# A change to a kernel

A Trainium2 kernel in Tile for eight cores. Each change is traced through the code before it is run; then its result is given, and at the end why.

## The inputs

From the reference program:

~~~python
D_MODEL = 1024
BATCH = 1
SEQ = 256
DEPTH = 2
GRID_W = 64
CTX_LEN = 256
EPS = 1e-6
ROPE_THETA = 10000.0
NEG = -1e30
HEAD_DIM = 64
BLOCK = 128
WINDOW = 128
FOURIER_DIM = D_MODEL // 2
FOURIER_GROUPS = 4
FOURIER_GROUP_DIM = FOURIER_DIM // FOURIER_GROUPS
WIN_HEADS = (D_MODEL // 2) // HEAD_DIM
WIN_KV_HEADS = WIN_HEADS // 4
MIX_IN_DIM = FOURIER_DIM + (WIN_HEADS + 2 * WIN_KV_HEADS) * HEAD_DIM
DIFF_HEADS = D_MODEL // (2 * HEAD_DIM)
FFN_DIM = 2816
N_EXPERTS = 8
TOP_K = 2
EXPERT_DIM = 7 * D_MODEL // 2
kernel_name = "hybrid_fourier_window_diffattn_moe_dit"
_drawn_inputs = setup_float32
def setup_float32(seed: int = 0) -> dict:
    key = jax.random.key(0)
    ks = jax.random.split(key, 20)
    n_even = (DEPTH + 1) // 2
    n_odd = DEPTH // 2
    f32 = jnp.float32
    def w(k, shape, fan_in, gain=1.0):
        return jax.random.normal(k, shape, f32) * (gain * fan_in ** -0.5)
    return {
        "x": jax.random.normal(ks[0], (BATCH, SEQ, D_MODEL), f32),
        "c": jax.random.normal(ks[1], (BATCH, D_MODEL), f32),
        "ctx": jax.random.normal(ks[2], (BATCH, CTX_LEN, D_MODEL), f32),
        "c_ctx": jax.random.normal(ks[3], (D_MODEL,), f32),
        "ada_w": w(ks[4], (DEPTH, D_MODEL, 6 * D_MODEL), D_MODEL, 0.5),
        "ada_b": 0.01 * jax.random.normal(ks[5], (DEPTH, 6 * D_MODEL), f32),
        "norm_g": 1.0 + 0.01 * jax.random.normal(ks[6], (DEPTH, 4, D_MODEL), f32),
        "mix_in_w": w(ks[7], (n_even, D_MODEL, MIX_IN_DIM), D_MODEL),
        "mix_out_w": w(ks[8], (n_even, D_MODEL, D_MODEL), D_MODEL),
        "win_sink": 0.5 * jax.random.normal(ks[9], (n_even, WIN_HEADS), f32),
        "diff_qkv_w": w(ks[10], (n_odd, D_MODEL, 3 * D_MODEL), D_MODEL),
        "diff_out_w": w(ks[11], (n_odd, D_MODEL, D_MODEL), D_MODEL),
        "diff_lambda": 0.1 * jax.random.normal(ks[12], (n_odd, 4, HEAD_DIM), f32),
        "diff_subln_g": 1.0 + 0.01 * jax.random.normal(ks[13], (n_odd, 2 * HEAD_DIM), f32),
        "ffn_in_w": w(ks[14], (n_even, D_MODEL, 2 * FFN_DIM), D_MODEL),
        "ffn_out_w": w(ks[15], (n_even, FFN_DIM, D_MODEL), FFN_DIM),
        "router_w": w(ks[16], (n_odd, D_MODEL, N_EXPERTS), D_MODEL),
        "expert_in_w": w(ks[17], (n_odd, N_EXPERTS, D_MODEL, 2 * EXPERT_DIM), D_MODEL),
        "expert_out_w": w(ks[18], (n_odd, N_EXPERTS, EXPERT_DIM, D_MODEL), EXPERT_DIM),
    }
def setup_float32(seed=0):
    import zlib
    import numpy as np
    out = dict(_drawn_inputs(seed))
    spreads = {}
    factors = {'norm_g': 3.357, 'win_sink': 64.0, 'diff_subln_g': 26.904}
    for name, (base, spread) in spreads.items():
        noise = np.random.default_rng([zlib.crc32(name.encode()), seed]).standard_normal(out[name].shape)
        drawn = base * np.exp(spread * noise) if base else spread * noise
        out[name] = __import__('jax').numpy.asarray(drawn.astype(out[name].dtype))
    for name, factor in factors.items():
        out[name] = (out[name] * factor).astype(out[name].dtype)
    return out
def setup_inputs():
    return {k: jnp.asarray(v).astype(jnp.bfloat16) for k, v in setup_float32(0).items()}
~~~

## The kernel

This version passes the check below. Parts that the changes do not touch are left out, as marked.

~~~python
import math
import numpy as np
import ml_dtypes
from concourse import mybir
import concourse.bass as bass
BF = mybir.dt.bfloat16
F32 = mybir.dt.float32
U32 = mybir.dt.uint32
F16 = mybir.dt.float16
FR = mybir.dt.float32r
AF = mybir.ActivationFunctionType
ALU = mybir.AluOpType
AX = mybir.AxisListType
ALL8 = ("core_a", "core_b", "hbm")
EPS = 1e-6
LAM_INIT = 0.8 - 0.6 * math.exp(-0.3 * 1)
CAP = 128
def input_shard_spec():
    return {
        "ada_w": (None, None, ALL8),
        "ffn_out_w": (None, ALL8, None),
        "expert_in_w": (None, ALL8, None, None),
        "expert_out_w": (None, ALL8, None, None),
    }
def _consts():
    bf = ml_dtypes.bfloat16
    ident = np.eye(128, dtype=np.float32)
    i = np.arange(128)
    m0 = np.where(i[None, :] <= i[:, None], 0.0, -1e30)
    m1 = np.where(i[None, :] >= i[:, None], 0.0, -1e30)
    L = 256
    n = np.arange(L)
    ang = 2 * np.pi * ((n[:, None] * n[None, :]) % L) / L
    CL = (np.cos(ang) / 16.0).reshape(2, 128, L)
    SL = (-np.sin(ang) / 16.0).reshape(2, 128, L)
    U = (i[:, None] < i[None, :]).astype(np.float32)
    cb = np.concatenate([ident, U, CL[0], CL[1], SL[0], SL[1]], axis=1).astype(np.float16)
    d = np.arange(128)
    angd = 2 * np.pi * ((d[:, None] * d[None, :]) % 128) / 128
    CD = np.cos(angd) / math.sqrt(128.0)
    SD = np.sin(angd) / math.sqrt(128.0)
# ... lines 42 to 52 left out
    iota = np.tile(np.arange(256, dtype=np.float32)[None, :], (128, 1))
    cf = np.concatenate([cos, sin, iota], axis=1).astype(np.float32)
    sel = np.zeros((8, 128, 8), np.float32)
    for r in range(8):
        sel[r, :, r] = 1.0
    mk = np.concatenate([ident, m0, m1], axis=1).astype(bf)
    return cb, cd, cf, sel, mk
def kernel(tc, ins, outs):
    nc = tc.nc
    pid = nc.sync.partition_id()
    G8 = [list(range(8))]
    V, S, P, T, SP = nc.vector, nc.scalar, nc.gpsimd, nc.tensor, nc.sync
# ... lines 65 to 70 left out
    SYNC = mybir.DependencyInfo(mybir.DependencyClass.Sync, mybir.DependencyReason.DATA)
    with tc.sbuf_pool(name="pp", bufs=1) as pp, tc.sbuf_pool(name="big", bufs=1) as big, \
            tc.sbuf_pool(name="tmp", bufs=2) as tmp, tc.psum_pool(name="ps", bufs=1) as ps, \
            tc.manual_schedule(engines={mybir.EngineType.Activation, mybir.EngineType.SP, mybir.EngineType.Pool}):
        def bank(shape, dt, name):
            return ps.tile(shape, dt, name=name, tag="bank", bufs=8)
        def mm(out, lhsT, rhs, start=True, stop=True, **kw):
            return T.matmul(out, lhsT, rhs, start=start, stop=stop, **kw)
        gate = [None]
        def ld(out, in_):
            d = SP.dma_start(out=out, in_=in_)
            if gate[0] is not None:
                tc.add_manual_dep(d.ins, gate[0].ins.name, SYNC)
                gate[0] = None
            return d
        vec = pp.tile([96, 128], BF, name="vec")
        V.memset(vec[64:96, :], 0.0)
        mkt = pp.tile([128, 384], BF, name="mkt")
# ... lines 89 to 93 left out
        aw = [big.tile([128, 8, 768], BF, name=f"aw{l}", tag="aw") for l in range(2)]
        def load_ada(l):
            src = ins["ada_w"][l].rearrange("(k p) n -> p k n", p=128)
            for h in range(4):
                ld(aw[l][:, 2 * h:2 * h + 2, :], src[:, 2 * h:2 * h + 2, :])
        XX = big.tile([128, 8, 1024], BF, name="XX", tag="s01")
        X = XX[:, 0:4, :]
# ... lines 101 to 103 left out
        cb = pp.tile([128, 1280], F16, name="cb")
        ld(cb[:, 0:256], cb_d[:, 0:256])
        adab_r = pp.tile([96, 128], BF, name="adab_r")
        load_ada(0)
        ld(adab_r[:], ins["ada_b"].rearrange("l (v p) -> (l v) p", p=128))
        identb = mkt[:, 0:128]
        mask = [mkt[:, 128:256], mkt[:, 256:384]]
        ident = cb[:, 0:128]
        U = cb[:, 128:256]
        CL = [cb[:, 256:512], cb[:, 512:768]]
        SL = [cb[:, 768:1024], cb[:, 1024:1280]]
        wAC = big.tile([128, 8192], BF, name="wAC", tag="wAC")
        wm = wAC[:, 0:3584].rearrange("p (k n) -> p k n", k=8)
        wf2 = wAC[:, 4096:7168].rearrange("p (k n) -> p k n", k=3)
        wo1 = big.tile([128, 8, 1024], BF, name="wo1", tag="wo")
        wf1 = big.tile([128, 8, 704], BF, name="wf1", tag="wB")
        Xo = tmp.tile([64, 1024], BF, name="Xo", tag="pay", bufs=1)
        cf = pp.tile([128, 768], F32, name="cf")
        cosT, sinT, iota = cf[:, 0:256], cf[:, 256:512], cf[:, 512:768]
        cd = pp.tile([128, 128], F16, name="cd")
        sel = pp.tile([128, 8], F32, name="sel")
        sinkb = pp.tile([128, 8], BF, name="sinkb")
        lv = pp.tile([128, 4, 64], BF, name="lv")
        rw = pp.tile([128, 8, 8], BF, name="rw")
        pidh = pid // 2
        pidq = pid // 4
        def load_mixer():
            wsrc = ins["mix_in_w"][0].rearrange("(k p) n -> p k n", p=128)
            ld(wm[:, :, 0:64], wsrc[:, :, bass.ds(pid * 64 + 512, 64)])
# ... lines 133 to 141 left out
            ld(Xo[32:64, :], ins["ctx"][0, bass.ds(pid * 32, 32), :])
        def load_wo1():
            for h in range(2):
                for r in range(2):
                    ld(wo1[64 * h:64 * h + 64, 4 * r:4 * r + 4, :],
                       ins["mix_out_w"][0, 512 * h + 256 * r:512 * h + 256 * r + 256, :].rearrange("(r p) n -> p r n", p=64))
        def load_ffn():
            fsrc = ins["ffn_in_w"][0].rearrange("(k p) n -> p k n", p=128)
            for h in range(2):
                for u in range(2):
                    ld(wf1[:, 4 * h:4 * h + 4, 352 * u:352 * u + 352], fsrc[:, 4 * h:4 * h + 4, bass.ds(pid * 352 + 2816 * u, 352)])
            ld(wf2[:, 0:2, :], ins["ffn_out_w"][0, 0:256, :].rearrange("(k p) n -> p k n", p=128))
            ld(wf2[0:96, 2, :], ins["ffn_out_w"][0, 256:352, :])
        ones = pp.tile([128, 128], BF, name="ones")
        V.memset(ones[:], 1.0 / 1024.0)
        one1 = pp.tile([128, 128], BF, name="one1")
        V.memset(one1[:], 1.0)
        epsT = pp.tile([128, 1], F32, name="epsT")
        P.memset(epsT[:], EPS)
        eps16 = pp.tile([128, 1], F32, name="eps16")
# ... lines 162 to 164 left out
        for i in range(64):
            mm(warm[:], ones[:], one1[:])
        vT = pp.tile([128, 96], F32, name="vT")
        pv = bank([128, 96], BF, "pv")
        T.transpose(pv[:], vec[:], identb[0:96, 0:96])
        V.tensor_copy(vT[:], pv[:])
        cin = vT[:, 64:80]
        ce = pp.tile([128, 16], F32, name="ce")
        S.activation(ce[:], cin, AF.Exp, scale=-1.0)
        V.tensor_scalar(ce[:], ce[:], 1.0, None, ALU.add)
        V.reciprocal(ce[:], ce[:])
        V.tensor_tensor(ce[:], ce[:], cin, ALU.mult)
        cs = pp.tile([128, 8, 4], F16, name="cs")
        cev = ce[:].rearrange("p (s k) -> p k s", s=2)
        V.tensor_copy(cs[:, :, 0:2], cev)
        V.tensor_tensor(cs[:, :, 2:4], cev, cs[:, :, 0:2], ALU.subtract)
        gT = vT[:, 0:64].rearrange("p (l i k) -> p l i k", l=2, i=4)
        bT = pp.tile([128, 96], F32, name="bT")
        mods = []
        def ada(l):
            pa = bank([128, 6, 4], F32, "pa")
            for j in range(6):
                for k in range(8):
                    mm(pa[:, j, :], aw[l][:, k, 128 * j:128 * j + 128], cs[:, k, :], start=k == 0, stop=k == 7)
            am = pp.tile([128, 12], F32, name=f"am{l}")
            amv = am[:].rearrange("p (j s) -> p j s", s=2)
            V.tensor_copy(amv, pa[:, :, 0:2])
            lastam = V.tensor_tensor(amv, amv, pa[:, :, 2:4], ALU.add)
            gate[0] = lastam
            if l == 0:
                load_mixer()
                load_ada(1)
            else:
                load_wo1()
            if l == 0:
                pb = bank([128, 96], BF, "pb")
                T.transpose(pb[:], adab_r[:], identb[0:96, 0:96])
                V.tensor_copy(bT[:], pb[:])
            ag = pp.tile([128, 8, 12], F32, name=f"ag{l}")
            with tc.collective(replica_groups=G8, shared_outs=[ag[:]], sems=1) as cc:
                snd = cc.remote_dma_broadcast_einops(ag[:], am[:], remote_sem=cc.sems[0], repeat="R p f -> S p R f")
                cc.wait_inc(cc.sems[0], 16, acquire=[ag[:]])
            md = pp.tile([128, 48, 2], F32, name=f"md{l}")
            V.tensor_tensor(md[:], ag[:].rearrange("p r (j s) -> p (r j) s", s=2),
                            bT[:, 48 * l:48 * l + 48].unsqueeze(2).to_broadcast([128, 48, 2]), ALU.add)
            m = {}
            for nm, vi in (("sh1", 0), ("sh2", 3)):
                m[nm] = md[:, 8 * vi:8 * vi + 8, :]
            for nm, vi, gi in (("A1", 1, 0), ("A2", 4, 2)):
                t = pp.tile([128, 8, 2], F32, name=f"{nm}_{l}")
                V.scalar_tensor_tensor(t[:], md[:, 8 * vi:8 * vi + 8, :], 1.0,
                                       gT[:, l, gi, :].unsqueeze(2).to_broadcast([128, 8, 2]), ALU.add, ALU.mult)
                m[nm] = t[:]
            for nm, vi, gi in (("G1", 2, 1), ("G2", 5, 3)):
                t = pp.tile([128, 8, 2], F32, name=f"{nm}_{l}")
# ... lines 220 to 223 left out
        ss = pp.tile([128, 4], F32, name="ss")
        for i in range(4):
            if i % 2 == 0:
                j = tmp.tile([128, 1024], BF, name="junk_a", tag="rt", bufs=1)
                S.activation(j[:], X[:, i, :], AF.Square, accum_out=ss[:, i:i + 1])
            else:
                j = tmp.tile([128, 1024], BF, name="junk_v", tag="mt", bufs=1)
                V.scalar_tensor_tensor(j[:], X[:, i, :], 1.0, X[:, i, :], ALU.mult, ALU.mult, accum_out=ss[:, i:i + 1])
        rs0 = pp.tile([128, 4], F32, name="rs0")
        S.activation(rs0[:], ss[:], AF.Ln, bias=epsT[:], scale=1.0 / 1024.0)
        S.activation(rs0[:], rs0[:], AF.Exp, scale=-0.5)
        dgx = tmp.tile([128, 8, 128], F16, name="dgx", tag="pT", bufs=1)
        for i in range(4):
            if i < 3:
                V.tensor_scalar(dgx[:, i, :], ident, rs0[:, i:i + 1], None, ALU.mult)
            else:
                S.activation(dgx[:, i, :], ident, AF.Copy, scale=rs0[:, i:i + 1])
        rhi = pp.tile([128, 4], F16, name="rhi")
        V.tensor_copy(rhi[:], rs0[:])
        rlo = pp.tile([128, 4], F32, name="rlo")
# ... lines 244 to 250 left out
        hT = big.tile([128, 8, 512], FR, name="hT", tag="wi2")
        wmr = big.tile([128, 8, 448], FR, name="wmr", tag="wi1")
# ... lines 253 to 261 left out
        xT = pp.tile([128, 8, 64], F32, name="xT", tag="xT")
# ... lines 263 to 285 left out
        qT = tmp.tile([64, 512], FR, name="qT", tag="mt", bufs=1)
        kT = tmp.tile([64, 512], FR, name="kT", tag="rt", bufs=1)
        r1 = tmp.tile([128, 256], F32, name="r1", tag="r1", bufs=1)
        r2 = tmp.tile([128, 256], F32, name="r2", tag="r2", bufs=1)
# ... lines 290 to 295 left out
        fT = tmp.tile([128, 512], F16, name="fT", tag="fT", bufs=1)
        S.copy(fT[:], zf[:])
        vt = tmp.tile([128, 4, 64], F16, name="vt", tag="vt", bufs=1)
        S.copy(vt[:], zv[:])
        sk = pp.tile([128, 1], F32, name="sk")
        sj = pp.tile([128, 8], F32, name="sj")
        V.tensor_tensor(sj[:], sinkb[:], sel[:], ALU.mult)
        V.tensor_reduce(sk[:], sj[:], AX.X, ALU.add)
        sk8 = pp.tile([128, 1], F32, name="sk8")
        V.tensor_scalar(sk8[:], sk[:], 8.0, None, ALU.mult)
        ada(1)
        mx = pp.tile([128, 4], F32, name="mx")
        nm = pp.tile([128, 4], F32, name="nm")
        sm = pp.tile([128, 4], F32, name="sm")
        es = pp.tile([128, 4], F32, name="es")
        rl = pp.tile([128, 4], F32, name="rl")
        pex = []
        for t in range(4):
# ... lines 314 to 324 left out
            e = tmp.tile([128, 512], F16, name="pe", tag=f"pe{t}", bufs=1)
# ... lines 326 to 334 left out
        fs = tmp.tile([128, 4, 128], F16, name="fs", tag="fs", bufs=1)
# ... lines 336 to 347 left out
        pT = tmp.tile([128, 4, 256], F16, name="pT", tag="pT", bufs=1)
        pTc = tmp.tile([128, 2, 256], F16, name="pTc", tag="pTc", bufs=1)
# ... lines 350 to 353 left out
        for kk in range(4):
            mm(oa[64:128, 0:256], vt[:, (kk + 2) % 4, :], pT[:, kk, :], kk == 0, kk == 3)
        for kk in range(2):
            mm(oa[64:128, 256:512], vt[:, 2 + kk, :], pTc[:, kk, :], kk == 0, kk == 1)
        o1 = tmp.tile([128, 8, 64], F16, name="o1", tag="o1", bufs=1)
        S.copy(o1[0:64].rearrange("p r (s t) -> p s r t", s=2), oy[0:64, :].rearrange("p (s r t) -> p s r t", s=2, r=8))
        V.tensor_copy(o1[64:128].rearrange("p r (s t) -> p s r t", s=2), oa[64:128, :].rearrange("p (s r t) -> p s r t", s=2, r=8))
        def a2a(dst, src):
            with tc.collective(replica_groups=G8, shared_outs=[dst], sems=1) as cc:
                cc.remote_dma_broadcast_einops(dst, src, remote_sem=cc.sems[0], rearrange="R p S f -> S p R f")
                return cc.wait_inc(cc.sems[0], 16, acquire=[dst])
        def ag(dst, src, pat, **kw):
            with tc.collective(replica_groups=G8, shared_outs=[dst], sems=1) as cc:
                cc.remote_dma_broadcast_einops(dst, src, remote_sem=cc.sems[0], repeat=pat, **kw)
                return cc.wait_inc(cc.sems[0], 16, acquire=[dst])
        oR = tmp.tile([128, 8, 64], F16, name="oR", tag="oR", bufs=1)
        gate[0] = a2a(oR[:], o1[:])
        load_ffn()
        def stats(srcs, eps):
            sq = tmp.tile([128, 8, 2, 32], BF, name="sq", tag="sq", bufs=1)
            pm = bank([128, 2, 32], F32, "pm")
            r = tmp.tile([128, 2, 2, 32], F32, name="rr", tag="rr")
            for i, src in enumerate(srcs):
                S.activation(sq[:, :, i, :], src, AF.Square)
                for k in range(8):
                    mm(pm[:, i, :], ones[:], sq[:, k, i, :], k == 0, k == 7)
            for i in range(len(srcs)):
                S.activation(r[:, 0, i, :], pm[:, i, :], AF.Ln, bias=eps[:])
                S.activation(r[:, 1, i, :], r[:, 0, i, :], AF.Exp, scale=-0.5)
            return [r[:, 1, i, :].unsqueeze(1).to_broadcast([128, 8, 32]) for i in range(len(srcs))]
        def bc(ap, s_):
            return ap[:, :, s_:s_ + 1].to_broadcast([128, 8, 32])
        def half(ap, s_):
            return ap[:, :, 32 * s_:32 * s_ + 32]
        def resid(y, xold, Gm, xnew, ns, eps=None):
            t = tmp.tile([128, 2, 8, 32], F32, name="rt", tag="rt", bufs=1)
            rs = stats([half(y, i) for i in range(ns)], eps or epsT)
            for i in range(ns):
                V.tensor_tensor(t[:, i], half(y, i), bc(Gm, i), ALU.mult)
            for i in range(ns):
                V.tensor_tensor(t[:, i], t[:, i], rs[i], ALU.mult)
                V.tensor_tensor(half(xnew, i), t[:, i], half(xold, i), ALU.add)
        def modul(x, A, sh, h, ns):
            t = tmp.tile([128, 2, 8, 32], F32, name="mt", tag="mt", bufs=1)
            rs = stats([half(x, i) for i in range(ns)], epsT)
            for i in range(ns):
                V.tensor_tensor(t[:, i], half(x, i), bc(A, i), ALU.mult)
            for i in range(ns):
                V.tensor_tensor(t[:, i], t[:, i], rs[i], ALU.mult)
                V.tensor_tensor(half(h, i), t[:, i], bc(sh, i), ALU.add)
        def outproj(w, o, F, nm):
            y = bank([128, 8, F], F32, nm)
            for c in range(8):
                for r in range(8):
                    mm(y[:, c, :], w[:, r, 128 * c:128 * c + 128], o[:, r, :], r == 0, r == 7)
            return y
        y1 = outproj(wo1, oR, 64, "y1")
        x1 = pp.tile([128, 8, 64], F32, name="x1")
        resid(y1[:], xT[:], m0["G1"], x1[:], 2)
        h2 = tmp.tile([128, 8, 64], F16, name="h2", tag="h2", bufs=1)
        modul(x1[:], m0["A2"], m0["sh2"], h2[:], 2)
        wq = big.tile([128, 8, 640], BF, name="wq", tag="wq")
        wo2 = big.tile([128, 8, 1024], BF, name="wo2", tag="wo")
        isrc = ins["expert_in_w"][0, 0].rearrange("(k p) n -> p k n", p=128)
        osrc = ins["expert_out_w"][0, 0].rearrange("(f p) n -> p f n", p=128)
        wi = []
        wx = []
        def load_l1():
            qsrc = ins["diff_qkv_w"][0].rearrange("(k p) n -> p k n", p=128)
            for j in range(3):
                ld(wq[:, :, 128 * j:128 * j + 128], qsrc[:, :, bass.ds(pid * 128 + 1024 * j, 128)])
            for h in range(2):
                ld(wo2[:, 4 * h:4 * h + 4, :], ins["diff_out_w"][0, 512 * h:512 * h + 512, :].rearrange("(r p) n -> p r n", p=128))
            ld(lv[:], ins["diff_lambda"][0].partition_broadcast(128))
            ld(rw[:], ins["router_w"][0].rearrange("(k p) e -> p k e", p=128))
        def load_wi(g):
            t = big.tile([128, 8, 2, 512], BF, name=f"wi{g}", tag=("wi0", "wi1", "wi2", "aw", "wB", "wAC", "s01")[g])
            for h in range(2):
                for u in range(2):
                    ld(t[:, 4 * h:4 * h + 4, u, :], isrc[:, 4 * h:4 * h + 4, 3584 * u + 512 * g:3584 * u + 512 * g + 512])
            wi.append(t)
        def load_wx(a, n, tg):
            t = big.tile([128, 4 * n, 1024], BF, name=f"wx{a}", tag=tg)
            for i in range(n):
                ld(t[:, 4 * i:4 * i + 4, :], osrc[:, 4 * a + 4 * i:4 * a + 4 * i + 4, :])
                wx.append(t[:, 4 * i:4 * i + 4, :])
        hA = big.tile([128, 8, 8, 64], F16, name="hA", tag="s2")
        S.preload_act_table_set("silu_and_others")
        gate[0] = ag(hA[:], h2[:], "R p k t -> S p R k t")
        load_l1()
        load_wi(0)
        act = tmp.tile([128, 3, 512], F16, name="act", tag="act", bufs=1)
        for j in range(3):
            n = 128 if j < 2 else 96
            pg = bank([128, 512], F32, "pg")
            pu = bank([128, 512], F32, "pu")
            for k in range(8):
                mm(pg[0:n, :], wf1[:, k, 128 * j:128 * j + n], hA[:, :, k, :], k == 0, k == 7)
            for k in range(8):
                mm(pu[0:n, :], wf1[:, k, 352 + 128 * j:352 + 128 * j + n], hA[:, :, k, :], k == 0, k == 7)
            sg = tmp.tile([128, 512], F32, name="sg", tag="sg", bufs=2)
            S.activation(sg[0:n, :], pg[0:n, :], AF.Silu)
            V.scalar_tensor_tensor(act[0:n, j, :], sg[0:n, :], 1.0 / 16.0, pu[0:n, :], ALU.mult, ALU.mult)
        S.preload_act_table_set("natural_log_exp_and_others")
        YY = big.tile([128, 2, 4096], F16, name="YY", tag="s01")
        yP = YY[:, 0, :].rearrange("p (r k t) -> p r k t", r=8, k=8)
        yR = YY[:, 1, :].rearrange("p (r f) -> p r f", r=8)
        for c in range(8):
            py = bank([128, 512], F32, "py")
            for j in range(3):
                n = 128 if j < 2 else 96
                mm(py[:], wf2[0:n, j, 128 * c:128 * c + 128], act[0:n, j, :], j == 0, j == 2)
            if c % 2:
                S.copy(yP[:, :, c, :], py[:].rearrange("p (r t) -> p r t", r=8))
            else:
                V.tensor_copy(yP[:, :, c, :], py[:].rearrange("p (r t) -> p r t", r=8))
        gate[0] = a2a(yR, YY[:, 0, :].rearrange("p (r f) -> p r f", r=8))
        load_wi(1)
        for j in range(2):
            for h in range(2):
                src = wq[:, :, 128 * j:128 * j + 128].rearrange("p k (b h d) -> p k b h d", h=2, d=16)[:, :, :, 1 - h, :]
                dst = wq[:, :, 384 + 128 * j:512 + 128 * j].rearrange("p k (b h d) -> p k b h d", h=2, d=16)[:, :, :, h, :]
                P.tensor_copy(dst, src)
        m1 = mods[1]
        def sum8(nmx, F):
            y = bank([128, 8, F], F32, nmx)
            yv = y[:].rearrange("p k t -> p (k t)")
            for r in range(8):
                mm(yv, ident, yR[:, r, 0:8 * F], r == 0, r == 7)
            return y
        y2 = sum8("y2", 64)
        x2 = pp.tile([128, 8, 64], F32, name="x2", tag="xT")
        resid(y2[:], x1[:], m0["G2"], x2[:], 2, eps16)
        h3 = tmp.tile([128, 8, 64], F16, name="h3", tag="h2", bufs=1)
        modul(x2[:], m1["A1"], m1["sh1"], h3[:], 2)
        hB = big.tile([128, 8, 8, 64], F16, name="hB", tag="s2")
        gate[0] = ag(hB[:], h3[:], "R p k t -> S p R k t")
        load_wi(2)
        load_wi(3)
# ... lines 493 to 505 left out
        q2 = tmp.tile([128, 256], FR, name="q2", tag="mt", bufs=1)
        k2 = tmp.tile([128, 512], FR, name="k2", tag="rt", bufs=1)
        zk4 = zk[:].rearrange("p (r s t) -> p r s t", r=8, s=2)
        r1 = tmp.tile([128, 256], F32, name="r1b", tag="r1", bufs=1)
        r2 = tmp.tile([128, 256], F32, name="r2b", tag="r2", bufs=1)
        V.tensor_tensor(r1[:], zq[:], cosT, ALU.mult)
        V.tensor_tensor(r2[:], zqr[:], sinT, ALU.mult)
        V.tensor_tensor(q2[:], r1[:], r2[:], ALU.add)
        S.copy(k2[:, 0:256].rearrange("p (r t) -> p r t", r=8), zk4[:, :, 1, :])
        r3 = tmp.tile([128, 256], F32, name="r3", tag="sg", bufs=2)
        r4 = tmp.tile([128, 256], F32, name="r4", tag="sg", bufs=2)
        V.tensor_tensor(r3[:].rearrange("p (r t) -> p r t", r=8), zk4[:, :, 0, :], cosT.rearrange("p (r t) -> p r t", r=8), ALU.mult)
        V.tensor_tensor(r4[:], zkr[:], sinT, ALU.mult)
        V.tensor_tensor(k2[:, 256:512], r3[:], r4[:], ALU.add)
        v2 = tmp.tile([128, 4, 128], F16, name="v2", tag="fs", bufs=1)
        vT2 = tmp.tile([128, 512], F16, name="vT2", tag="fT", bufs=1)
        S.copy(vT2[:].rearrange("p (s r t) -> p r s t", s=2, r=8), zvT[:].rearrange("p (r s t) -> p r s t", r=8, s=2))
        pv2 = bank([128, 4, 128], F16, "pv2")
        for i in range(4):
            j = (i + 2) % 4
            T.transpose(pv2[:, i, :], vT2[:, 128 * j:128 * j + 128], ident)
        V.tensor_copy(v2[:], pv2[:])
        lp = pp.tile([128, 2, 64], F32, name="lp")
        l4 = lv[:].rearrange("p (a b) d -> p a b d", b=2)
        V.tensor_tensor(lp[:], l4[:, :, 0, :], l4[:, :, 1, :], ALU.mult)
        ldm = pp.tile([128, 2], F32, name="ldm")
        V.tensor_reduce(ldm[:], lp[:], AX.X, ALU.add)
        le = pp.tile([128, 2], F32, name="le")
        S.activation(le[:], ldm[:], AF.Exp)
        nl = pp.tile([128, 1], F32, name="nl")
        V.tensor_tensor(nl[:], le[:, 1:2], le[:, 0:1], ALU.subtract)
        V.tensor_scalar(nl[:], nl[:], -LAM_INIT, None, ALU.add)
        mx2 = pp.tile([128, 4], F32, name="mx2")
        nm2 = pp.tile([128, 4], F32, name="nm2")
        sm2 = pp.tile([128, 4], F32, name="sm2")
        dg = tmp.tile([128, 4, 128], F16, name="dg", tag="pTc", bufs=1)
        wTt = [tmp.tile([128, 4, 128], F16, name=f"wTt{t}", tag=("o1", "oR")[t], bufs=1) for t in range(2)]
        po2 = bank([128, 2, 128], F32, "po2")
        o2n = tmp.tile([128, 2, 128], F16, name="o2n", tag="o2n", bufs=1)
        so = pp.tile([128, 2], F32, name="so")
        for t in range(2):
            pe = []
            for c in range(2):
                ix = 2 * t + c
                sc = bank([128, 512], F32, f"sd{ix}")
                mm(sc[:], q2[64 * c:64 * c + 64, 128 * t:128 * t + 128], k2[64 * c:64 * c + 64, :])
                V.tensor_reduce(mx2[:, ix:ix + 1], sc[:], AX.X, ALU.max)
                V.tensor_scalar(nm2[:, ix:ix + 1], mx2[:, ix:ix + 1], -0.125, None, ALU.mult)
                e = tmp.tile([128, 512], F16, name="pd", tag=f"pe{ix}", bufs=1)
                S.activation(e[:], sc[:], AF.Exp, bias=nm2[:, ix:ix + 1], scale=0.125, accum_out=sm2[:, ix:ix + 1])
                V.reciprocal(sm2[:, ix:ix + 1], sm2[:, ix:ix + 1])
                if c:
                    V.tensor_tensor(sm2[:, ix:ix + 1], sm2[:, ix:ix + 1], nl[:], ALU.mult)
                V.tensor_scalar(dg[:, ix, :], ident, sm2[:, ix:ix + 1], None, ALU.mult)
                pe.append(e)
            pw = bank([128, 4, 128], F32, "pw")
            for kk in range(4):
                for c in range(2):
                    mm(pw[:, kk, :], pe[c][:, 128 * kk:128 * kk + 128], dg[:, 2 * t + c, :], c == 0, c == 1)
            V.tensor_copy(wTt[t][:, 0:2, :], pw[:, 0:2, :])
            S.copy(wTt[t][:, 2:4, :], pw[:, 2:4, :])
            for kk in range(4):
                mm(po2[:, t, :], wTt[t][:, kk, :], v2[:, kk, :], kk == 0, kk == 3)
            j = tmp.tile([128, 128], F32, name="jo", tag="jo", bufs=1)
            S.activation(j[:], po2[:, t, :], AF.Square, accum_out=so[:, t:t + 1])
            S.activation(so[:, t:t + 1], so[:, t:t + 1], AF.Ln, bias=epsT[:], scale=1.0 / 128.0)
            S.activation(so[:, t:t + 1], so[:, t:t + 1], AF.Exp, scale=-0.5)
            V.tensor_scalar(o2n[:, t, :], po2[:, t, :], so[:, t:t + 1], None, ALU.mult)
        gsub = pp.tile([128, 1], F32, name="gsub")
        V.tensor_scalar(gsub[:], vT[:, 80:81], 1.0 - LAM_INIT, None, ALU.mult)
        pot = bank([128, 256], F16, "pot")
        for t in range(2):
            T.transpose(pot[:, 128 * t:128 * t + 128], o2n[:, t, :], ident)
        o2 = tmp.tile([128, 8, 32], F16, name="o2", tag="o2", bufs=1)
        V.tensor_scalar(o2[:].rearrange("p r t -> p (r t)"), pot[:], gsub[:], None, ALU.mult)
        oR2 = tmp.tile([128, 8, 32], F16, name="oR2", tag="oR2", bufs=1)
        gate[0] = a2a(oR2[:], o2[:])
        load_wi(5)
        y3 = outproj(wo2, oR2, 32, "y3")
        x3 = pp.tile([128, 8, 32], F32, name="x3")
        resid(y3[:], x2[:, :, 0:32], m1["G1"], x3[:], 1)
        h4 = tmp.tile([128, 8, 32], F32, name="h4", tag="pT", bufs=1)
        modul(x3[:], m1["A2"], m1["sh2"], h4[:], 1)
        rwf = pp.tile([128, 8, 8], F32, name="rwf")
        V.tensor_copy(rwf[:], rw[:])
        h4b = tmp.tile([128, 8, 32], F16, name="h4b", tag="r2", bufs=1)
        S.copy(h4b[:], h4[:])
        pay = tmp.tile([32, 1040], F16, name="pay", tag="pay", bufs=1)
        plg = bank([32, 8], F32, "plg")
        for k in range(8):
            mm(plg[:], h4[:, k, :], rwf[:, k, :], k == 0, k == 7)
        ph = bank([32, 1024], F16, "ph")
        for k in range(8):
            T.transpose(ph[:, 128 * k:128 * k + 128], h4b[:, k, :], ident)
        S.copy(pay[:, 0:512], ph[:, 0:512])
        lg = pp.tile([32, 8], F32, name="lg")
        V.tensor_copy(lg[:], plg[:])
        m8 = pp.tile([32, 8], F32, name="m8")
        i8 = pp.tile([32, 8], U32, name="i8")
        V.max_with_indices(m8[:], i8[:], lg[:])
        i8f = pp.tile([32, 2], F32, name="i8f")
        V.tensor_copy(i8f[:], i8[:, 0:2])
        dm = pp.tile([32, 1], F32, name="dm")
        V.tensor_tensor(dm[:], m8[:, 1:2], m8[:, 0:1], ALU.subtract)
        g2e = pp.tile([32, 1], F32, name="g2e")
        S.activation(g2e[:], dm[:], AF.Exp)
        g1 = pp.tile([32, 1], F32, name="g1")
        V.tensor_scalar(g1[:], g2e[:], 1.0, None, ALU.add)
        V.reciprocal(g1[:], g1[:])
        g2 = pp.tile([32, 1], F32, name="g2")
        V.tensor_tensor(g2[:], g2e[:], g1[:], ALU.mult)
        c1 = pp.tile([32, 8], F32, name="c1")
        V.tensor_scalar(c1[:], iota[0:32, 0:8], i8f[:, 0:1], g1[:], ALU.is_equal, ALU.mult)
        c2 = pp.tile([32, 8], F32, name="c2")
        V.tensor_scalar(c2[:], iota[0:32, 0:8], i8f[:, 1:2], g2[:], ALU.is_equal, ALU.mult)
        V.tensor_tensor(c1[:], c1[:], c2[:], ALU.add)
        V.tensor_copy(pay[:, 1024:1032], c1[:])
        V.tensor_tensor(pay[:, 1032:1040], c1[:], pay[:, 1024:1032], ALU.subtract)
        V.tensor_copy(pay[:, 512:1024], ph[:, 512:1024])
        ht = big.tile([128, 2, 1040], F16, name="ht", tag="ht")
        S.preload_act_table_set("silu_and_others")
        gate[0] = ag(ht[:], pay[:], "R (p j) c -> S (R p) j c", sizes={"p": 16, "j": 2})
        load_wi(6)
        for a, n, tg in ((0, 1, "s2"), (1, 1, "wq"), (2, 2, "wo"), (4, 2, "wi0"), (6, 1, "wi1")):
            load_wx(a, n, tg)
        cw = ht[:, :, 1024:1040].rearrange("p j (a e) -> p j a e", a=2)
        gsel = pp.tile([128, 2, 2, 8], F32, name="gsel")
        V.tensor_tensor(gsel[:], cw, sel[:].unsqueeze(1).unsqueeze(1).to_broadcast([128, 2, 2, 8]), ALU.mult)
        ghl = pp.tile([128, 2, 2], F16, name="ghl")
        with nc.allow_low_precision("one nonzero term"):
            V.tensor_reduce(ghl[:], gsel[:], AX.X, ALU.add)
        mk = pp.tile([128, 2], F16, name="mk")
        V.tensor_scalar(mk[:], ghl[:, :, 0], 0.0, None, ALU.is_gt)
        pp2 = bank([128, 2], F32, "pp2")
        mm(pp2[:], U, mk[:], True, False)
        mm(pp2[:, 1:2], one1[:], mk[:, 0:1], False, True)
        slot = pp.tile([128, 2], F32, name="slot")
        V.scalar_tensor_tensor(slot[:], mk[:], -1000.0, pp2[:], ALU.mult, ALU.add)
        V.tensor_scalar(slot[:], slot[:], 1000.0, None, ALU.add)
        Gm = tmp.tile([128, 2, CAP], F16, name="Gm", tag="h2", bufs=1)
        for j in range(2):
            V.tensor_scalar(Gm[:, j, :], iota[:, 0:CAP], slot[:, j:j + 1], None, ALU.is_equal)
        hE = tmp.tile([128, 8, CAP], F16, name="hE", tag="pT", bufs=1)
        for kk in range(2):
            pg = bank([128, 4, CAP], F32, "pgt")
            for k2_ in range(4):
                k = 4 * kk + k2_
                for j in range(2):
                    mm(pg[:, k2_, :], ht[:, j, 128 * k:128 * k + 128], Gm[:, j, :], j == 0, j == 1)
            if kk:
                S.copy(hE[:, 4 * kk:4 * kk + 4, :], pg[:])
            else:
                V.tensor_copy(hE[:, 4 * kk:4 * kk + 4, :], pg[:])
        pgt = bank([CAP, 2], F32, "pgs")
        for j in range(2):
            mm(pgt[:], Gm[:, j, :], ghl[:, j, :], j == 0, j == 1)
        gs = pp.tile([CAP, 1], F32, name="gs")
        V.tensor_reduce(gs[:], pgt[:], AX.X, ALU.add)
        pGT = bank([CAP, 2, 128], F16, "pGT")
        for j in range(2):
            T.transpose(pGT[:, j, :], Gm[:, j, :], ident)
        GT = tmp.tile([CAP, 256], F16, name="GT", tag="r1", bufs=1)
        V.tensor_copy(GT[:].rearrange("p (q j) -> p j q", j=2), pGT[:])
        def eout(g):
            for f4 in range(4):
                for h in range(2):
                    mm(ye[h][0:CAP, :], aE[g][:, f4, :], wx[g][:, f4, 512 * h:512 * h + 512], g == 0 and f4 == 0, g == 6 and f4 == 3)
        ye = [bank([128, 512], F32, f"ye{h}") for h in range(2)]
        aE = [tmp.tile([128, 4, CAP], BF, name=f"aE{g}", tag="aE", bufs=3) for g in range(7)]
        for g in range(7):
            for f4 in range(4):
                f = 4 * g + f4
                pf = bank([128, 2, CAP], F32, "pf")
                for u in range(2):
                    for k in range(8):
                        mm(pf[:, u, :], wi[g][:, k, u, 128 * f4:128 * f4 + 128], hE[:, k, :], k == 0, k == 7)
                sg = tmp.tile([128, CAP], F32, name="sge", tag="sge", bufs=3)
                S.activation(sg[:], pf[:, 0, :], AF.Silu)
                V.tensor_tensor(aE[g][:, f4, :], sg[:], pf[:, 1, :], ALU.mult)
            if g:
                eout(g - 1)
        eout(6)
        S.preload_act_table_set("natural_log_exp_and_others")
        yes = tmp.tile([CAP, 1024], BF, name="yes", tag="rt", bufs=1)
        V.tensor_scalar(yes[:, 0:512], ye[0][0:CAP, :], gs[:], None, ALU.mult)
        S.activation(yes[:, 512:1024], ye[1][0:CAP, :], AF.Copy, scale=gs[:])
        yQ = big.tile([128, 8, 8, 32], BF, name="yQ", tag="wAC")
        for c2_ in range(4):
            pz = bank([128, 2, 256], F32, "pz")
            for ci in range(2):
                c = 2 * c2_ + ci
                mm(pz[:, ci, :], yes[:, 128 * c:128 * c + 128], GT[:])
            dst = yQ[:, :, 2 * c2_:2 * c2_ + 2, :].rearrange("p r c t -> p c r t")
            srcv = pz[:].rearrange("p c (r t) -> p c r t", r=8)
            if c2_ % 2:
                S.copy(dst, srcv)
            else:
                V.tensor_copy(dst, srcv)
        yS = big.tile([128, 8, 256], BF, name="yS", tag="ht")
        a2a(yS[:], yQ[:].rearrange("p r k t -> p r (k t)"))
        y4 = bank([128, 8, 32], F32, "y4")
        for r in range(8):
            mm(y4[:].rearrange("p k t -> p (k t)"), identb, yS[:, r, :], r == 0, r == 7)
        x4 = tmp.tile([128, 8, 32], BF, name="x4", tag="x4", bufs=1)
        resid(y4[:], x3[:], m1["G2"], x4[:], 1)
        pfin = bank([32, 1024], BF, "pfin")
        for k in range(8):
            T.transpose(pfin[:, 128 * k:128 * k + 128], x4[:, k, :], identb)
        xf = tmp.tile([32, 1024], BF, name="xf", tag="pay", bufs=1)
        V.tensor_copy(xf[:, 0:512], pfin[:, 0:512])
        S.copy(xf[:, 512:1024], pfin[:, 512:1024])
        of = big.tile([32, 8, 1024], BF, name="of", tag="wi2")
        ag(of[:], xf[:], "R t c -> S t R c")
        SP.dma_start(out=outs[0][0].rearrange("(r t) c -> t r c", r=8), in_=of[:])
~~~

## The check

Each version is built for the chip and then run in the instruction-level simulator with its race detector on. The run must end, and the outputs must be finite and agree with the reference within bounds. A version can fail by a data race, a semaphore race, a deadlock, NaN or inf, wrong values, a read of memory that it has not written, or a refusal by the build. The simulator fills memory that was never written with NaN and refuses most reads of bytes that still belong to an earlier tile. Tile gives a tile its slot at its first write; tiles of one tag take their slots in the order in which the code first writes them, while other ready work may be reordered; a deadlock over slots is found when the kernel is built. The race detector takes semaphore waits and drains, with what follows from them, as order. Queue order serves between TensorE's matmuls and transposes, except in the row-tile case below; on another engine it does not order a compute instruction's write after an earlier compute instruction's read, whatever the distance. It also counts as data races, when nothing orders them, two engines on one PSUM bank and 32-partition quadrant, reads included; two matmuls from different row tiles of one tiling mode into one bank and quadrant; and two Pool instructions in which different Q7 cores both read or both write the same 16 partitions, the cores being counted from each operand's start partition. A wait on an engine's compute instruction covers its earlier compute instructions. Most reads of SBUF or PSUM bytes last written under another tensor's name are refused, padding included.

## Change 1, to the kernel above

~~~diff
--- before.py
+++ after.py
@@ -14,7 +14,7 @@
 ALL8 = ("core_a", "core_b", "hbm")
 EPS = 1e-6
 LAM_INIT = 0.8 - 0.6 * math.exp(-0.3 * 1)
-CAP = 128
+CAP = 256
 def input_shard_spec():
     return {
         "ada_w": (None, None, ALL8),
@@ -590,14 +590,18 @@
         V.tensor_copy(rwf[:], rw[:])
         h4b = tmp.tile([128, 8, 32], F16, name="h4b", tag="r2", bufs=1)
         S.copy(h4b[:], h4[:])
-        pay = tmp.tile([32, 1040], F16, name="pay", tag="pay", bufs=1)
-        plg = bank([32, 8], F32, "plg")
-        for k in range(8):
-            mm(plg[:], h4[:, k, :], rwf[:, k, :], k == 0, k == 7)
+        pay = tmp.tile([32, 1024], F16, name="pay", tag="pay", bufs=1)
+        gp = pp.tile([32, 16], F16, name="gp")
         ph = bank([32, 1024], F16, "ph")
         for k in range(8):
             T.transpose(ph[:, 128 * k:128 * k + 128], h4b[:, k, :], ident)
         S.copy(pay[:, 0:512], ph[:, 0:512])
+        V.tensor_copy(pay[:, 512:1024], ph[:, 512:1024])
+        plg = bank([32, 8], F32, "plg")
+        for k in range(8):
+            mm(plg[:], h4[:, k, :], rwf[:, k, :], k == 0, k == 7)
+        ht = big.tile([128, 2, 1024], F16, name="ht", tag="ht")
+        ag(ht[:], pay[:], "R (p j) c -> S (R p) j c", sizes={"p": 16, "j": 2})
         lg = pp.tile([32, 8], F32, name="lg")
         V.tensor_copy(lg[:], plg[:])
         m8 = pp.tile([32, 8], F32, name="m8")
@@ -619,16 +623,15 @@
         c2 = pp.tile([32, 8], F32, name="c2")
         V.tensor_scalar(c2[:], iota[0:32, 0:8], i8f[:, 1:2], g2[:], ALU.is_equal, ALU.mult)
         V.tensor_tensor(c1[:], c1[:], c2[:], ALU.add)
-        V.tensor_copy(pay[:, 1024:1032], c1[:])
-        V.tensor_tensor(pay[:, 1032:1040], c1[:], pay[:, 1024:1032], ALU.subtract)
-        V.tensor_copy(pay[:, 512:1024], ph[:, 512:1024])
-        ht = big.tile([128, 2, 1040], F16, name="ht", tag="ht")
+        V.tensor_copy(gp[:, 0:8], c1[:])
+        V.tensor_tensor(gp[:, 8:16], c1[:], gp[:, 0:8], ALU.subtract)
+        gt = pp.tile([128, 2, 16], F16, name="gt")
         S.preload_act_table_set("silu_and_others")
-        gate[0] = ag(ht[:], pay[:], "R (p j) c -> S (R p) j c", sizes={"p": 16, "j": 2})
+        gate[0] = ag(gt[:], gp[:], "R (p j) c -> S (R p) j c", sizes={"p": 16, "j": 2})
         load_wi(6)
         for a, n, tg in ((0, 1, "s2"), (1, 1, "wq"), (2, 2, "wo"), (4, 2, "wi0"), (6, 1, "wi1")):
             load_wx(a, n, tg)
-        cw = ht[:, :, 1024:1040].rearrange("p j (a e) -> p j a e", a=2)
+        cw = gt[:].rearrange("p j (a e) -> p j a e", a=2)
         gsel = pp.tile([128, 2, 2, 8], F32, name="gsel")
         V.tensor_tensor(gsel[:], cw, sel[:].unsqueeze(1).unsqueeze(1).to_broadcast([128, 2, 2, 8]), ALU.mult)
         ghl = pp.tile([128, 2, 2], F16, name="ghl")
@@ -639,62 +642,91 @@
         pp2 = bank([128, 2], F32, "pp2")
         mm(pp2[:], U, mk[:], True, False)
         mm(pp2[:, 1:2], one1[:], mk[:, 0:1], False, True)
+        pn = bank([1, 1], F32, "pn")
+        for j in range(2):
+            mm(pn[:], one1[:, 0:1], mk[:, j:j + 1], j == 0, j == 1)
+        nI = pp.tile([1, 1], mybir.dt.int32, name="nI")
+        V.tensor_scalar(nI[:], pn[:], 1.0, None, ALU.max)
         slot = pp.tile([128, 2], F32, name="slot")
         V.scalar_tensor_tensor(slot[:], mk[:], -1000.0, pp2[:], ALU.mult, ALU.add)
         V.tensor_scalar(slot[:], slot[:], 1000.0, None, ALU.add)
-        Gm = tmp.tile([128, 2, CAP], F16, name="Gm", tag="h2", bufs=1)
+        Gm = tmp.tile([128, 2, CAP], BF, name="Gm", tag="h2", bufs=1)
         for j in range(2):
-            V.tensor_scalar(Gm[:, j, :], iota[:, 0:CAP], slot[:, j:j + 1], None, ALU.is_equal)
-        hE = tmp.tile([128, 8, CAP], F16, name="hE", tag="pT", bufs=1)
-        for kk in range(2):
-            pg = bank([128, 4, CAP], F32, "pgt")
-            for k2_ in range(4):
-                k = 4 * kk + k2_
+            V.tensor_scalar(Gm[:, j, :], iota[:], slot[:, j:j + 1], None, ALU.is_equal)
+        sr = {}
+        for eng in (T, V, S):
+            n = eng.value_load(nI[0:1, 0:1], min_val=1, max_val=CAP)
+            one, two = eng.shape_register(0), eng.shape_register(1)
+            eng.move_shape([one, two], [[(1, n)], [(1, n), (CAP, 2)]])
+            sr[eng] = (one, two)
+        r1n = sr[T][0]
+        def mmn(out, lhsT, rhs, start, stop, **kw):
+            return T.matmul(out.shape_from_register(r1n), lhsT, rhs.shape_from_register(r1n), start=start, stop=stop, **kw)
+        def copyn(i, dst, src):
+            if i % 2:
+                return S.activation(dst.shape_from_register(sr[S][1]), src.shape_from_register(sr[S][1]), AF.Copy)
+            return V.tensor_copy(dst.shape_from_register(sr[V][1]), src.shape_from_register(sr[V][1]))
+        hE = tmp.tile([128, 8, CAP], BF, name="hE", tag="pT", bufs=1)
+        for kk in range(4):
+            pg = bank([128, 2, CAP], F32, "pgt")
+            for k2_ in range(2):
+                k = 2 * kk + k2_
                 for j in range(2):
-                    mm(pg[:, k2_, :], ht[:, j, 128 * k:128 * k + 128], Gm[:, j, :], j == 0, j == 1)
-            if kk:
-                S.copy(hE[:, 4 * kk:4 * kk + 4, :], pg[:])
-            else:
-                V.tensor_copy(hE[:, 4 * kk:4 * kk + 4, :], pg[:])
-        pgt = bank([CAP, 2], F32, "pgs")
-        for j in range(2):
-            mm(pgt[:], Gm[:, j, :], ghl[:, j, :], j == 0, j == 1)
-        gs = pp.tile([CAP, 1], F32, name="gs")
-        V.tensor_reduce(gs[:], pgt[:], AX.X, ALU.add)
-        pGT = bank([CAP, 2, 128], F16, "pGT")
-        for j in range(2):
-            T.transpose(pGT[:, j, :], Gm[:, j, :], ident)
-        GT = tmp.tile([CAP, 256], F16, name="GT", tag="r1", bufs=1)
-        V.tensor_copy(GT[:].rearrange("p (q j) -> p j q", j=2), pGT[:])
+                    mmn(pg[:, k2_, :], ht[:, j, 128 * k:128 * k + 128], Gm[:, j, :], j == 0, j == 1)
+            copyn(kk, hE[:, 2 * kk:2 * kk + 2, :], pg[:])
         def eout(g):
             for f4 in range(4):
-                for h in range(2):
-                    mm(ye[h][0:CAP, :], aE[g][:, f4, :], wx[g][:, f4, 512 * h:512 * h + 512], g == 0 and f4 == 0, g == 6 and f4 == 3)
-        ye = [bank([128, 512], F32, f"ye{h}") for h in range(2)]
+                for c in range(8):
+                    mmn(ye[c // 2][:, c % 2, :], wx[g][:, f4, 128 * c:128 * c + 128], aE[g][:, f4, :],
+                        g == 0 and f4 == 0, g == 6 and f4 == 3, skip_group_check=True)
+        ye = [bank([128, 2, CAP], F32, f"ye{h}") for h in range(4)]
+        pfb = [bank([128, 2, CAP], F32, f"pf{h}") for h in range(4)]
+        for t in pfb:
+            V.memset(t[:], 0.0)
         aE = [tmp.tile([128, 4, CAP], BF, name=f"aE{g}", tag="aE", bufs=3) for g in range(7)]
         for g in range(7):
             for f4 in range(4):
                 f = 4 * g + f4
-                pf = bank([128, 2, CAP], F32, "pf")
+                pf = pfb[f % 4]
                 for u in range(2):
                     for k in range(8):
-                        mm(pf[:, u, :], wi[g][:, k, u, 128 * f4:128 * f4 + 128], hE[:, k, :], k == 0, k == 7)
-                sg = tmp.tile([128, CAP], F32, name="sge", tag="sge", bufs=3)
+                        mmn(pf[:, u, :], wi[g][:, k, u, 128 * f4:128 * f4 + 128], hE[:, k, :], k == 0, k == 7)
+                sg = tmp.tile([128, CAP], F32, name="sge", tag="sge", bufs=2)
                 S.activation(sg[:], pf[:, 0, :], AF.Silu)
                 V.tensor_tensor(aE[g][:, f4, :], sg[:], pf[:, 1, :], ALU.mult)
             if g:
                 eout(g - 1)
         eout(6)
         S.preload_act_table_set("natural_log_exp_and_others")
-        yes = tmp.tile([CAP, 1024], BF, name="yes", tag="rt", bufs=1)
-        V.tensor_scalar(yes[:, 0:512], ye[0][0:CAP, :], gs[:], None, ALU.mult)
-        S.activation(yes[:, 512:1024], ye[1][0:CAP, :], AF.Copy, scale=gs[:])
+        pgs = bank([128, 2, 2], F32, "pgs")
+        pGT = bank([128, 2, 2, 128], BF, "pGT")
+        for sl in range(2):
+            for j in range(2):
+                mm(pgs[:, sl, :], Gm[:, j, 128 * sl:128 * sl + 128], ghl[:, j, :], j == 0, j == 1)
+                T.transpose(pGT[:, sl, j, :], Gm[:, j, 128 * sl:128 * sl + 128], identb)
+        gs = pp.tile([128, 2], F32, name="gs")
+        V.tensor_reduce(gs[:], pgs[:], AX.X, ALU.add)
+        GT = tmp.tile([128, 2, 256], BF, name="GT", tag="r1", bufs=1)
+        for sl in range(2):
+            V.tensor_copy(GT[:, sl, :].rearrange("p (q j) -> p j q", j=2), pGT[:, sl, :, :])
+        yb = big.tile([128, 8, CAP], BF, name="yb", tag="wi2")
+        V.memset(yb[:], 0.0)
+        for i in range(4):
+            copyn(i, yb[:, 2 * i:2 * i + 2, :], ye[i][:])
+        yes = big.tile([128, 2, 1024], BF, name="yes", tag="aw")
+        for sl in range(2):
+            pyt = bank([128, 1024], BF, "pyt")
+            for c in range(8):
+                T.transpose(pyt[:, 128 * c:128 * c + 128], yb[:, c, 128 * sl:128 * sl + 128], identb)
+            V.tensor_scalar(yes[:, sl, 0:512], pyt[:, 0:512], gs[:, sl:sl + 1], None, ALU.mult)
+            S.activation(yes[:, sl, 512:1024], pyt[:, 512:1024], AF.Copy, scale=gs[:, sl:sl + 1])
         yQ = big.tile([128, 8, 8, 32], BF, name="yQ", tag="wAC")
         for c2_ in range(4):
             pz = bank([128, 2, 256], F32, "pz")
             for ci in range(2):
                 c = 2 * c2_ + ci
-                mm(pz[:, ci, :], yes[:, 128 * c:128 * c + 128], GT[:])
+                for sl in range(2):
+                    mm(pz[:, ci, :], yes[:, sl, 128 * c:128 * c + 128], GT[:, sl, :], sl == 0, sl == 1)
             dst = yQ[:, :, 2 * c2_:2 * c2_ + 2, :].rearrange("p r c t -> p c r t")
             srcv = pz[:].rearrange("p c (r t) -> p c r t", r=8)
             if c2_ % 2:
~~~

### Trace

1. The diff, in order.
- `CAP` goes from 128 to 256, so every tile with a CAP dimension changes shape.
- The payload is split. `pay` is [32,1024], `gp` and `gt` are new pp tiles, `ht` is [128,2,1024], and there are two `ag` collectives.
- `ph` is now written before `plg`, both under tag "bank".
- `pn` (bank), `nI` (int32) and shape registers on T, V and S hold the token count n.
- `Gm` and `hE` become BF in tags h2 and pT. `pgt` becomes four tiles of [128,2,256] F32.
- `eout` is transposed: `ye` is four banks [128,2,CAP], written through `mmn` with `skip_group_check=True`.
- `pfb` is four fixed banks cleared with `V.memset`. `sge` drops to 2 bufs.
- `pgs`, `pGT`, `gs` and `GT` move after the expert loop. `yb` (tag wi2) and `pyt` are new, `yes` moves to tag aw, and `pz` accumulates over sl.

2. Payload split: is anything of `pay` unwritten when sent? `S.copy(pay[:, 0:512]...)` and `V.tensor_copy(pay[:, 512:1024]...)` cover 1024 columns on 32 partitions. `gp[:, 0:8]` and `gp[:, 8:16]` cover all 16. Each collective has its own `cc.sems[0]` and waits for 16 with `acquire=[dst]`. The first `ag` leaves `gate[0]` alone, and the second sets it before `load_wi(6)`. `cw` reads `gt[:]`, written under its own name by the second collective. This closes on `acquire=[dst]`.

3. `ph` before `plg`: could slot order stall? `ph` is 1024 x 2 = 2048 B, one bank, and its two reads now come directly after the transposes. `plg` is read by `V.tensor_copy(lg[:], plg[:])`. Neither needs the other released, so no cycle appears.

4. n: `pn` sums `one1[:, 0:1]` against `mk[:, j]` over j=0,1 with start then stop, giving the count of routed tokens on partition 0. `V.tensor_scalar(nI[:], pn[:], 1.0, None, ALU.max)` writes it, at least 1 and at most 256. The three `value_load` calls read `nI[0:1, 0:1]` after that write. Slots run from 0 to n-1: `pp2` column 0 is an exclusive prefix over `U`, and column 1 adds the total of column 0. `iota[:]` is 256 wide, matching CAP.

5. Stale columns: are any past n read?
- `hE`: `copyn` writes n of each 256, and the later `mmn` reads `rhs.shape_from_register(r1n)`, n again.
- `pf`: Silu reads all 256 columns, and `V.memset(t[:], 0.0)` wrote all of them first. VectorE may write fp32 PSUM.
- `aE` is then written in full, since `sg` and `pf` are full.
- `ye` is read by `copyn` over n columns.
- `yb` is memset in full before `copyn`, so the transposes of slots n to 255 read zeros.
The memsets close this one.

6. Shapes. `hE` needs K = 128 tokens per j, with `ht[:, j, 128k:...]` as lhsT and output [128, n]. In `eout`, `wx[g][:, f4, 128c:128c+128]` is K=128, M=128 and `aE[g][:, f4, :]` supplies n moving columns. F16 `ht` beside BF `Gm` resembles the existing F16 `ident` beside BF operands only in width. Mixed 16-bit operands also occur in `mm(pa[:, j, :], aw..., cs...)`, BF by F16. Transposes of BF data use `identb` into BF `pGT` and `pyt`, with even unit-step runs.

7. PSUM slots: four `pfb` plus four `ye` are eight of eight. `ye[0..3]` are first written in `eout(0)`, after f=7. By then `pp2`, `pn` and the four `pgt` tiles have had their reads, so they can be released. `pgs` and `pGT` then take banks freed by `pfb`, and `pyt` needs more only after `copyn` has drained `ye`. Nothing in the chain waits on a later tile.

8. Accumulation in `pf`: for u=0 all eight k run, then u=1 starts. The u=1 `start` clears the bits of the whole bank but not its data, and the u=0 group is already finished. Nothing is lost. `pgt` runs both j per column block before the next block, and so do `pgs` and `pz`.

9. Accumulation in `ye`: does each group also finish before its bank neighbour starts? `bank([128, 2, CAP], F32, ...)` is 2 x 256 x 4 = 2048 B, exactly one bank, so c=0 and c=1 share `ye[0]`. The loop is f4 outer, c inner, with `start = g == 0 and f4 == 0`.
- g=0, f4=0, c=0: start. Columns 0..n-1 are overwritten and their bits set.
- g=0, f4=0, c=1: start again in the same bank, over all four quadrants. The Trainium skill's PSUM page says such a matmul clears the bits over the whole 2 KiB bank, not the data, so c=0's bits are now clear. Columns 256..256+n-1 are set.
- g=0, f4=1, c=0: start False and bits clear, so it overwrites. The f=0 product is gone, and the bits are set from here.
- g=0, f4=1, c=1: bits set, so it adds correctly.
- g=3, f4=2, c=0 and c=1: both add.
- g=6, f4=3: both add and stop.
So c = 0, 2, 4, 6 hold 27 of 28 expert blocks, and c = 1, 3, 5, 7 hold 28. No start follows to repair it, and `ye` gets no memset with start-free matmuls. `skip_group_check=True` only silences a check. The hardware raises no error for this.

10. Size of the loss: one block of 128 out of 3584 hidden units, for 512 of the 1024 channels. For random weights that is about sqrt(1/28), near 19 percent of the routed output there. `resid` normalises y4 and scales it by G2 before adding x3, and `norm_g` is enlarged by 3.357. The error therefore persists in the output, although the tolerance is not printed.

11. Space, in bytes per partition. big: eight 16384 slots, s2 8192, wq 10240, ht 4096, together 153600. tmp comes to about 43008, where pT gained 2048, aE 3072 and sge 512. Printed pp tiles padded to 32 come to about 18752. The sum is about 215360, and before the change about 209696. Against 208 KiB = 212992 this would be over; against 224 KiB = 229376 it fits. The 16 KiB difference is the software-DGE descriptor scratch, while the printed loads issue from SP. Whether the builder holds that scratch back here is not shown, so a build refusal stays a real alternative without being established.

12. Late tiles: `yb` in wi2 is first written after wi2's last matmul, and `yes` in aw after wi3's. `GT` is 1024 B in r1, equal to the old tile. These close on the release of the earlier users.

13. Weighing: the `ye` fault occurs on every schedule, since TensorE writes land in issue order. Only a refusal for space would be met earlier, and that rests on an unseen reservation. The forecast is finite but wrong values, from even channel blocks that lose their first expert block.

Verdict before the run: it gives wrong values (chance of passing: 6 in 100).

### Result

The version was refused by the build.

~~~text
ValueError: Not enough space for pool "tmp" with 42 kb per partition, max_allocated=0 in MemoryType.SB. There was 39.53125 kb per partition left
Pool allocated at kernel.py:81
~~~

## Trying a fix

Step 11 counted 43008 bytes for tmp, the message's 42 kb, against 40480 left (39.53125 kb): short 2528. Moving sge into idle sg (2048) and x4 into idle o2 (512) saves 2560. Step 9's hidden ye fault is cured by zeroed banks and no start; either bit state then sums correctly.

~~~diff
--- before.py
+++ after.py
@@ -679,8 +679,8 @@
                 for c in range(8):
                     mmn(ye[c // 2][:, c % 2, :], wx[g][:, f4, 128 * c:128 * c + 128], aE[g][:, f4, :],
-                        g == 0 and f4 == 0, g == 6 and f4 == 3, skip_group_check=True)
+                        False, g == 6 and f4 == 3, skip_group_check=True)
         ye = [bank([128, 2, CAP], F32, f"ye{h}") for h in range(4)]
         pfb = [bank([128, 2, CAP], F32, f"pf{h}") for h in range(4)]
-        for t in pfb:
+        for t in ye + pfb:
             V.memset(t[:], 0.0)
         aE = [tmp.tile([128, 4, CAP], BF, name=f"aE{g}", tag="aE", bufs=3) for g in range(7)]
@@ -692,5 +692,5 @@
                     for k in range(8):
                         mmn(pf[:, u, :], wi[g][:, k, u, 128 * f4:128 * f4 + 128], hE[:, k, :], k == 0, k == 7)
-                sg = tmp.tile([128, CAP], F32, name="sge", tag="sge", bufs=2)
+                sg = tmp.tile([128, CAP], F32, name="sge", tag="sg", bufs=2)
                 S.activation(sg[:], pf[:, 0, :], AF.Silu)
                 V.tensor_tensor(aE[g][:, f4, :], sg[:], pf[:, 1, :], ALU.mult)
@@ -739,5 +739,5 @@
         for r in range(8):
             mm(y4[:].rearrange("p k t -> p (k t)"), identb, yS[:, r, :], r == 0, r == 7)
-        x4 = tmp.tile([128, 8, 32], BF, name="x4", tag="x4", bufs=1)
+        x4 = tmp.tile([128, 8, 32], BF, name="x4", tag="o2", bufs=1)
         resid(y4[:], x3[:], m1["G2"], x4[:], 1)
         pfin = bank([32, 1024], BF, "pfin")
~~~

The pool tmp falls to 40448 bytes, 32 below what was left. The tiles r3, r4 and o2 have had their last use before their slots are taken again. All eight banks are held from the memsets on, and their earlier users are read before that, so no cycle over slots appears. Each ye block then sums 28 products. The untested shape registers and the value loads, which the refusal kept from running, remain the main risk. Chance of passing: 72 in 100.

The patched version passed the check.

The run confirms that the build now finds room and that the values agree with the reference; nothing was run on a chip. It cures the space fault. No run tested the space hunks or the `ye` hunk alone, so step 9's wrong values remain read from the code. The patch gives up little: the `ye` banks are taken before the expert loop instead of at `eout(0)`, and only 32 B stay free. No other printed place needs mending.

## Why change 1 failed

The rule is the builder's sum over pools: `pp`, `big` and `tmp` together must stay within what the Trainium skill's SBUF page gives as about 208 KiB usable on trn2, 224 less the 16 KiB descriptor scratch. The message fits that ceiling: about 212,800 less 153600 for `big` and the 40480 left gives about 18,700 for `pp`, in line with the 18752 of the printed tiles. Before the change `tmp` was 37408 B, with `hE` at 2048, three `aE` tiles of 1024, three `sge` tiles of 512 and `pay` at 2080, and it fitted.

The second fault has its rule on the skill's PSUM page: a start clears the written-bits of the whole 2 KiB bank in the quadrants it writes, so two groups open at once in the same bank and quadrant cannot both start. Banks set to zero with no start at all are sound on trn2. Before the change each `ye` bank held one group of [CAP, 512], started once, and nothing shared its bank.

On a chip. The build refuses this version, so no program exists and nothing reaches a chip.

The trace in hindsight. Step 11 formed the right sum, "The sum is about 215360", and saw that 212992 would be exceeded. It then left the ceiling open: "Whether the builder holds that scratch back here is not shown". Step 13 ranked the refusal below wrong values because it "rests on an unseen reservation". The assumption was that loads issued from SP might free the scratch. The sum was over by at least 2368 B, and a build refusal precedes every value.

Step 9's fault follows from the code and the PSUM page but was not run. The patched version lacks it: start is `False` and `for t in ye + pfb:` clears the banks. Step 10's error size was also not run. Step 12's "equal to the old tile" is true of the slot's earlier tiles `r1` and `r1b`, 1024 B each, but not of the old `GT`, which was 512 B; the slot did not grow. Step 6's "existing F16 `ident` beside BF operands" is borne out by no printed matmul; its other example, BF `aw` by F16 `cs`, is.

To carry over. When tiles grow or are added, add the pools in bytes with `bufs` and padding, and hold the sum against the 208 KiB usable on trn2; a sum already over it is a build refusal, ranked ahead of any value fault.
